# A change to a kernel

A Trainium2 kernel in Tile. Each change is traced through the code before it is run; then its result is given, and at the end why.

## The reference

~~~python
import jax, jax.numpy as jnp
from jax import lax
import numpy as np
D_MODEL = 1024
BATCH = 1
SEQ = 2048
DEPTH = 1
D_MIX = D_MODEL
D_MLSTM = D_MIX // 2
D_POOL = D_MIX - D_MLSTM
N_MLSTM_HEADS = 4
HEAD_DIM = D_MLSTM // N_MLSTM_HEADS
POOL_WINDOWS = (2, 4, 8, 16)
N_POOL_GROUPS = len(POOL_WINDOWS)
POOL_GROUP_DIM = D_POOL // N_POOL_GROUPS
N_DIRS = 2
N_GATE_COLS = N_DIRS * 2 * N_MLSTM_HEADS
D_IN_PROJ = 4 * D_MLSTM + N_GATE_COLS + D_POOL
D_FF = 4 * D_MODEL
CHUNK = 128
EPS = 1e-6
kernel_name = "hybrid_mlstm_pool_adaln_encoder"
def _rmsnorm(x, g):
    xf = x.astype(jnp.float32)
    y = xf * lax.rsqrt(jnp.mean(xf * xf, axis=-1, keepdims=True) + EPS)
    return (y * g.astype(jnp.float32)).astype(x.dtype)
def _modulate(h, shift, scale):
    return h * (1 + scale[:, None, :]) + shift[:, None, :]
def _mlstm_scan(q, k, v, log_i, log_f):
    B, H, S, Dh = q.shape
    nc = S // CHUNK
    def to_chunks(a):
        a = a.reshape((B, H, nc, CHUNK) + a.shape[3:])
        return jnp.moveaxis(a, 2, 0)
    xs = (to_chunks(q), to_chunks(k), to_chunks(v), to_chunks(log_f), to_chunks(log_i))
    tril = jnp.tril(jnp.ones((CHUNK, CHUNK), dtype=bool))
    def step(carry, inp):
        C, n, m = carry
        q_c, k_c, v_c, lf, li = inp
        b = jnp.cumsum(lf, axis=-1)
        d = b[..., :, None] - b[..., None, :] + li[..., None, :]
        d = jnp.where(tril, d, -jnp.inf)
        inter = b + m[..., None]
        m_t = jnp.maximum(inter, jnp.max(d, axis=-1))
        w = jnp.exp(d - m_t[..., None])
        a = jnp.exp(inter - m_t)
        s = jnp.einsum('bhtd,bhsd->bhts', q_c, k_c) * w
        num = (jnp.einsum('bhts,bhse->bhte', s, v_c)
               + a[..., None] * jnp.einsum('bhtd,bhde->bhte', q_c, C))
        den = jnp.sum(s, axis=-1) + a * jnp.einsum('bhtd,bhd->bht', q_c, n)
        h = num / jnp.maximum(jnp.abs(den), jnp.exp(-m_t))[..., None]
        b_last = b[..., -1]
        g = b_last[..., None] - b + li
        m_new = jnp.maximum(b_last + m, jnp.max(g, axis=-1))
        decay = jnp.exp(b_last + m - m_new)
        wk = jnp.exp(g - m_new[..., None])
        C_new = decay[..., None, None] * C + jnp.einsum('bhs,bhsd,bhse->bhde', wk, k_c, v_c)
        n_new = decay[..., None] * n + jnp.einsum('bhs,bhsd->bhd', wk, k_c)
        return (C_new, n_new, m_new), h
    init = (jnp.zeros((B, H, Dh, Dh), jnp.float32),
            jnp.zeros((B, H, Dh), jnp.float32),
            jnp.zeros((B, H), jnp.float32))
    _, hs = lax.scan(step, init, xs)
    return jnp.moveaxis(hs, 0, 2).reshape(B, H, S, Dh)
def _multiscale_pool(u, w_pool, pool_scale):
    B, S, _ = u.shape
    uf = u.astype(jnp.float32).reshape(B, S, N_POOL_GROUPS, POOL_GROUP_DIM)
    prefix = jnp.concatenate([jnp.zeros_like(uf[:, :1]), jnp.cumsum(uf, axis=1)], axis=1)
    t = jnp.arange(S)
    means = []
    for gi, win in enumerate(POOL_WINDOWS):
        lo = jnp.clip(t - win // 2, 0, S)
        hi = jnp.clip(t + win // 2, 0, S)
        p = prefix[:, :, gi]
        cnt = (hi - lo).astype(jnp.float32)
        means.append((p[:, hi] - p[:, lo]) / cnt[None, :, None])
    pooled = jnp.stack(means, axis=2)
    mixed = (pooled - uf).astype(u.dtype)
    y = jnp.einsum('bsgc,gce->bsge', mixed, w_pool).reshape(B, S, D_POOL)
    return y * pool_scale
def _mixer(h, w_in, b_igate, b_fgate, g_head, w_pool, pool_scale, w_out):
    B, S, _ = h.shape
    H = N_MLSTM_HEADS
    proj = jnp.einsum('bsd,dp->bsp', h, w_in)
    cuts = [D_MLSTM, 2 * D_MLSTM, 3 * D_MLSTM, 4 * D_MLSTM, 4 * D_MLSTM + N_GATE_COLS]
    q, k, v, o, gates, u = jnp.split(proj, cuts, axis=-1)
    def heads(a):
        return a.reshape(B, S, H, HEAD_DIM).transpose(0, 2, 1, 3).astype(jnp.float32)
    qh = heads(q) * (HEAD_DIM ** -0.5)
    kh = heads(k)
    vh = heads(v)
    gates = gates.astype(jnp.float32).reshape(B, S, N_DIRS, 2, H).transpose(2, 3, 0, 4, 1)
    log_i = gates[:, 0] + b_igate.astype(jnp.float32)[:, None, :, None]
    log_f = jax.nn.log_sigmoid(gates[:, 1] + b_fgate.astype(jnp.float32)[:, None, :, None])
    def flip(a):
        return jnp.flip(a, axis=2)
    h_fwd = _mlstm_scan(qh, kh, vh, log_i[0], log_f[0])
    h_bwd = flip(_mlstm_scan(flip(qh), flip(kh), flip(vh), flip(log_i[1]), flip(log_f[1])))
    hm = h_fwd + h_bwd
    hm = hm * lax.rsqrt(jnp.mean(hm * hm, axis=-1, keepdims=True) + EPS)
    hm = hm * g_head.astype(jnp.float32).reshape(H, 1, HEAD_DIM)
    hm = hm.transpose(0, 2, 1, 3).reshape(B, S, D_MLSTM)
    y_a = (jax.nn.sigmoid(o.astype(jnp.float32)) * hm).astype(h.dtype)
    y_b = _multiscale_pool(u, w_pool, pool_scale)
    y = jnp.concatenate([y_a, y_b], axis=-1)
    return jnp.einsum('bsm,md->bsd', y, w_out)
def setup_inputs(seed: int = 0) -> dict:
    key = jax.random.key(seed)
    ks = jax.random.split(key, 17)
    f32 = jnp.float32
    H = N_MLSTM_HEADS
    def nrm(k, shape, scale):
        return jax.random.normal(k, shape, f32) * scale
    x = nrm(ks[0], (BATCH, SEQ, D_MODEL), 1.0)
    c = nrm(ks[1], (BATCH, D_MODEL), 1.0)
    w_ada = nrm(ks[2], (DEPTH, D_MODEL, 6 * D_MODEL), D_MODEL ** -0.5)
    b_ada = nrm(ks[3], (DEPTH, 6 * D_MODEL), 0.02)
    g_mix = 1.0 + nrm(ks[4], (DEPTH, D_MODEL), 0.05)
    w_in = nrm(ks[5], (DEPTH, D_MODEL, D_IN_PROJ), D_MODEL ** -0.5)
    b_igate = nrm(ks[6], (DEPTH, N_DIRS, H), 0.1)
    b_fgate = (jnp.broadcast_to(jnp.linspace(3.0, 6.0, H, dtype=f32), (DEPTH, N_DIRS, H))
               + nrm(ks[7], (DEPTH, N_DIRS, H), 0.1))
    g_head = 1.0 + nrm(ks[8], (DEPTH, D_MLSTM), 0.05)
    w_pool = nrm(ks[9], (DEPTH, N_POOL_GROUPS, POOL_GROUP_DIM, POOL_GROUP_DIM), POOL_GROUP_DIM ** -0.5)
    pool_scale = 1.0 + nrm(ks[10], (DEPTH, D_POOL), 0.1)
    w_out = nrm(ks[11], (DEPTH, D_MIX, D_MODEL), D_MIX ** -0.5)
    g_ffn = 1.0 + nrm(ks[12], (DEPTH, D_MODEL), 0.05)
    w_ff1 = nrm(ks[13], (DEPTH, D_MODEL, D_FF), D_MODEL ** -0.5)
    w_ff2 = nrm(ks[14], (DEPTH, D_FF, D_MODEL), D_FF ** -0.5)
    g_final = 1.0 + nrm(ks[15], (D_MODEL,), 0.05)
    return {"x": x, "c": c, "w_ada": w_ada, "b_ada": b_ada, "g_mix": g_mix, "w_in": w_in,
            "b_igate": b_igate, "b_fgate": b_fgate, "g_head": g_head, "w_pool": w_pool,
            "pool_scale": pool_scale, "w_out": w_out, "g_ffn": g_ffn, "w_ff1": w_ff1,
            "w_ff2": w_ff2, "g_final": g_final}
def reference(x, c, w_ada, b_ada, g_mix, w_in, b_igate, b_fgate, g_head, w_pool,
              pool_scale, w_out, g_ffn, w_ff1, w_ff2, g_final):
    c_act = jax.nn.silu(c)
    for l in range(DEPTH):
        mod = c_act @ w_ada[l] + b_ada[l]
        sh1, sc1, gt1, sh2, sc2, gt2 = jnp.split(mod, 6, axis=-1)
        h = _modulate(_rmsnorm(x, g_mix[l]), sh1, sc1)
        x = x + gt1[:, None, :] * _mixer(h, w_in[l], b_igate[l], b_fgate[l], g_head[l],
                                         w_pool[l], pool_scale[l], w_out[l])
        h = _modulate(_rmsnorm(x, g_ffn[l]), sh2, sc2)
        a = jnp.square(jax.nn.relu(jnp.einsum('bsd,df->bsf', h, w_ff1[l])))
        x = x + gt2[:, None, :] * jnp.einsum('bsf,fd->bsd', a, w_ff2[l])
    return _rmsnorm(x, g_final)
_drawn_inputs = setup_inputs
def setup_inputs(seed=0):
    import zlib
    import numpy as np
    out = dict(_drawn_inputs(seed))
    spreads = {}
    factors = {'b_igate': 8.0, 'g_head': 5.602}
    for name, (base, spread) in spreads.items():
        noise = np.random.default_rng([zlib.crc32(name.encode()), seed]).standard_normal(out[name].shape)
        drawn = base * np.exp(spread * noise) if base else spread * noise
        out[name] = __import__('jax').numpy.asarray(drawn.astype(out[name].dtype))
    for name, factor in factors.items():
        out[name] = (out[name] * factor).astype(out[name].dtype)
    return out
~~~

## The kernel

This version passes the check below. Parts that the changes do not touch are left out, as marked.

~~~python
from contextlib import ExitStack
import concourse.bass as bass
import concourse.tile as tile
from concourse import mybir
from concourse.masks import make_identity
from concourse._compat import with_exitstack
F32 = mybir.dt.float32
F32R = mybir.dt.float32r
BF16 = mybir.dt.bfloat16
AF = mybir.ActivationFunctionType
ALU = mybir.AluOpType
PSUM = bass.MemoryType.PSUM
DRAM = bass.MemoryType.DRAM
P = 128
D = 1024
T = 2048
KT = D // P
NT = T // P
NB = T // 512
H = 4
DFF = 4096
NF = DFF // P
EPS = 1e-6
WIN = (2, 4, 8, 16)
NEG = -1.0e30
EVERY = 2
MODS = (range(16, 20), range(20, 28), range(28, 38), range(38, 48))
VG = 272
@with_exitstack
def block_kernel(ctx, tc, x, x_t, cb, w_ada, b_ada, g_mix, g_ffn, g_head, p_scale, w_col, w_vg,
                 w_v2, w_o, w_1, w_2, w_pool, b_gate, edge, g_fin, out):
    nc = tc.nc
# ... lines 33 to 43 stand in the diff
    def evt(name):
        return wp.tile([P, 516], F32, tag="ev", name=name, bufs=3)
    def mm(name):
        return psA.tile([P, 512], F32, tag="mm", name=name)
    def tp(name):
        return psA.tile([P, 512], F32, tag="tp", name=name)
    ident = const.tile([P, P], F32, name="ident")
    make_identity(nc, ident)
    ones = const.tile([P, P], F32, name="ones")
    gp.memset(ones, 1.0)
    mhalf = const.tile([P, 4], F32, name="mhalf")
    gp.memset(mhalf, -0.5)
    def small(name, src, n):
        t = const.tile([P, n], F32, name=name)
        dma(t, src)
        return t
    c_bc = wp.tile([P, D], F32, tag="bc", name="c_bc", bufs=1)
    c_row = raw("c_row")[0:1]
    dma(c_row, cb)
    bada = small("bada", b_ada, 48)
    gmix = small("gmix", g_mix, KT)
    mod = const.tile([P, 48], F32, name="mod")
    s1 = const.tile([P, KT], F32, name="s1")
    s2 = const.tile([P, KT], F32, name="s2")
    G2 = const.tile([P, 2, P], F32, name="G2")
    rstd2 = const.tile([P, NT], F32, name="rstd2")
    def late_consts():
        return (small("gffn", g_ffn, KT), small("ghead", g_head, H), small("pscale", p_scale, 4),
                small("bgate", b_gate, 2))
    qk_d = [[dram.tile([P, 2, 512], F32, name=f"qkd{h}_{b}") for b in range(NB)] for h in range(H)]
    kw_d = [[dram.tile([P, 4, P], F32, name=f"kwd{h}_{b}") for b in range(NB)] for h in range(H)]
    v_d = [dram.tile([H, P, 4, 129], F32, name=f"vd{b}") for b in range(NB)]
    o_d = [dram.tile([P, H, 512], F32, name=f"od{b}") for b in range(NB)]
    hm_d = [dram.tile([P, H, 512], F32, name=f"hmd{b}") for b in range(NB)]
    yb_d = [dram.tile([P, 4, 512], F32, name=f"ybd{b}") for b in range(NB)]
# ... lines 79 to 85 stand in the diff
        dma(w, w_ada[j])
        ve.scalar_tensor_tensor(w, w, 1.0, c_bc, ALU.mult, ALU.mult, accum_out=mod[:, j:j + 1])
        ve.tensor_tensor(mod[:, j:j + 1], mod[:, j:j + 1], bada[:, j:j + 1], ALU.add)
    def rstd_of(dst, ss, n):
        m = dst.shape[1]
        gp.tensor_scalar(dst, ss, 1.0 / n, EPS, ALU.mult, ALU.add)
        gp.tensor_tensor(dst, dst, mhalf[:, :m], ALU.pow)
    Hh, Hl = [None] * NB, [None] * NB
    with tc.tile_pool(name="pv", bufs=1) as pv, tc.tile_pool(name="psV", bufs=2, space=PSUM) as psV:
        sgc = pv.tile([P, D], F32, tag="xt", name="sgc", bufs=4)
        for n in range(2):
            q = slice(512 * n, 512 * n + 512)
            ps = tp(f"c{n}")
            pe.matmul(ps, ones[0:1, :], c_row[:, q], start=True, stop=True)
            sc.activation(sgc[:, q], ps, AF.Sigmoid)
            ve.tensor_tensor(c_bc[:, q], ps, sgc[:, q], ALU.mult)
        def stats(i, t):
            ss = rstd2[:, i:i + 1]
            junk = evt(f"jk{i}").bitcast(BF16)
            sc.activation(junk[:, :D], t, AF.Square, accum_out=ss)
            rstd_of(ss, ss, D)
# ... lines 107 to 113 stand in the diff
                t = pv.tile([P, D], F32, tag="xt", name=f"xt{i}", bufs=4)
                dma(t, x[i * P:(i + 1) * P, :])
                ts.append(t)
            for i in range(4):
                ve.tensor_scalar(ts[i], ts[i], stats(i, ts[i]), None, ALU.mult)
            h_tiles(0)
            return ts
        def later_block(b):
            dg = evt(f"dg{b}")[:, :512].rearrange("p (j n) -> p j n", j=4)
            for j in range(4):
                i = 4 * b + j
                t = raw(f"xs{i}")
                dma(t, x[i * P:(i + 1) * P, :])
                ve.tensor_scalar(dg[:, j], ident, stats(i, t), None, ALU.mult)
            h_tiles(b)
            xk = []
            for q in range(4):
                t = pv.tile([P, 2, 512], F32, tag="xt", name=f"xk{b}_{q}", bufs=4)
                dma(t, x_t[b, 2 * q:2 * q + 2].rearrange("a p n -> p a n"))
# ... lines 133 to 139 left out
        def split_k(b, k, src):
            hf = pv.tile([P, 512], F32, tag="hf", name=f"hf{b}_{k}", bufs=2)
            sc.activation(hf, src, AF.Identity, bias=mod[:, k:k + 1], scale=s1[:, k:k + 1])
            sc.copy(Hh[b][:, k, :], hf)
            ve.tensor_tensor(Hl[b][:, k, :], hf, asf(Hh[b][:, k, :]), ALU.subtract)
# ... lines 145 to 149 left out
        def norm_later(b, rb, xk, k):
            ve.tensor_tensor(xk[k], xk[k], rb, ALU.mult)
            split_k(b, k, xk[k])
        vgh, vgl, v2h, v2l = [], [], [], []
        def vg_weights():
            for p2 in range(KT // 2):
                r = raw(f"vg{p2}", 2 * VG).rearrange("p (a n) -> p a n", a=2)
                dma(r, w_vg[:, 2 * p2:2 * p2 + 2, :])
                hh = pv.tile([P, 2, VG], F32R, name=f"vgh{p2}")
                hl = pv.tile([P, 2, VG], F32R, name=f"vgl{p2}")
                sc.copy(hh, r)
                ve.tensor_tensor(hl, r, asf(hh), ALU.subtract)
                vgh.extend((hh[:, 0], hh[:, 1]))
                vgl.extend((hl[:, 0], hl[:, 1]))
            for p4 in range(KT // 4):
                r = raw(f"v2{p4}").rearrange("p (a n) -> p a n", a=4)
                dma(r, w_v2[:, 4 * p4:4 * p4 + 4, :])
                hh = wp.tile([P, 4, 256], F32R, tag="whi", name=f"v2h{p4}")
                hl = wp.tile([P, 4, 256], F32R, tag="wlo", name=f"v2l{p4}")
                sc.copy(hh, r)
                gp.tensor_tensor(hl, r, asf(hh), ALU.subtract)
                v2h.extend(hh[:, a] for a in range(4))
                v2l.extend(hl[:, a] for a in range(4))
        vacc = {}
        def vg_mm(i, k):
            b, j = divmod(i, 4)
            if k == 0 and i == 2:
                vacc[i] = (mm(f"vgp{i}"), mm(f"v2p{i}"))
            elif k == 0 and i == 3:
                vacc[i] = (tp(f"vgp{i}"), psV.tile([P, 512], F32, tag="v2", name=f"v2p{i}"))
            elif k == 0:
# ... lines 181 to 183 left out
            hh, hl = Hh[b][:, k, j * P:(j + 1) * P], Hl[b][:, k, j * P:(j + 1) * P]
            st, en = k == 0, k == KT - 1
            pe.matmul(pa[:, :VG], hh, vgh[k], start=st, stop=False)
            pe.matmul(pb[:, :256], hh, v2h[k], start=st, stop=False)
            pe.matmul(pa[:, :VG], hh, vgl[k], start=False, stop=False)
            pe.matmul(pb[:, :256], hh, v2l[k], start=False, stop=False)
            pe.matmul(pa[:, :VG], hl, vgh[k], start=False, stop=en)
            pe.matmul(pb[:, :256], hl, v2h[k], start=False, stop=en)
        def vg_out(i):
            b, j = divmod(i, 4)
            pa, pb = vacc.pop(i)
            g = G2.rearrange("p w (d h c) -> p d w h c", d=2, h=H)[:, :, :, :, i]
            ve.tensor_copy(g, pa[:, 0:16].rearrange("p (d w h) -> p d w h", d=2, w=2))
            vt = evt(f"vt{i}").rearrange("p (h e) -> p h e", h=H)
            sc.copy(vt[:, 0:2, 0:P], pa[:, 16:VG].rearrange("p (h e) -> p h e", h=2))
            ve.tensor_copy(vt[:, 2:4, 0:P], pb[:, 0:256].rearrange("p (h e) -> p h e", h=2))
            gp.memset(vt[:, :, P:P + 1], 1.0)
            dma(v_d[b][:, :, j, :].rearrange("h p e -> p h e"), vt)
        for k in range(KT):
            if k % 2 == 0:
                ada = big.tile([P, 4, D], F32, tag="big", name=f"ada_{k}")
# ... lines 205 to 211 left out
            ve.scalar_tensor_tensor(s1[:, k:k + 1], mod[:, 8 + k:9 + k], 1.0, gmix[:, k:k + 1],
                                    ALU.add, ALU.mult)
            norm_first(ts, k)
        for b in range(NB):
            if b + 1 < NB:
                dg, xk = later_block(b + 1)
            for j in range(4):
                for k in range(KT):
                    vg_mm(4 * b + j, k)
                    if j == 0 and k == 5 and b + 1 < NB:
                        rb = rms_rows(b + 1, dg)
                        for q in range(KT):
                            norm_later(b + 1, rb, xk, q)
                vg_out(4 * b + j)
    gstack = ExitStack()
    gc = gstack.enter_context(tc.tile_pool(name="gc", bufs=1))
# ... lines 228 to 231 left out
    def gate_rows(pg):
# ... lines 233 to 235 left out
        ps = tp("gT")
        pe.transpose(ps[:, 0:P], G2[:, 0], ident)
        pe.transpose(ps[:, P:2 * P], G2[:, 1], ident)
        ve.tensor_scalar(li, ps[:, 0:P], bgate[:, 0:1], None, ALU.add)
        ve.tensor_scalar(lf, ps[:, P:2 * P], bgate[:, 1:2], None, ALU.add)
        sc.activation(t0, lf, AF.Abs)
        sc.activation(t0, t0, AF.Exp, scale=-1.0)
        sc.activation(t0, t0, AF.Ln, bias=1.0)
        ve.scalar_tensor_tensor(lf, lf, 0.0, t0, ALU.min, ALU.subtract)
# ... lines 245 to 255 left out
        ps = tp("gL")
# ... lines 257 to 272 left out
        ps = tp("gM")
# ... lines 274 to 287 left out
        sc.activation(a, u, AF.Exp, bias=mp)
# ... lines 289 to 291 left out
        sc.activation(wk, v, AF.Exp, bias=ul)
        sc.activation(m_, m_, AF.Exp, scale=-1.0)
# ... lines 294 to 296 left out
        ps = tp("gC")
# ... lines 298 to 306 left out
        ps = tp("gD")
        pe.matmul(ps[:, 0:P], ones, dd, start=True, stop=True)
        ve.tensor_copy(decb, ps[:, 0:P])
    def col_weights(ci):
        r = raw(f"wr{ci}").rearrange("p (k n) -> p k n", k=KT)
        dma(r, w_col[ci])
        hh = wp.tile([P, KT, P], F32R, tag="whi", name=f"wh{ci}")
        hl = wp.tile([P, KT, P], F32R, tag="wlo", name=f"wl{ci}")
# ... lines 315 to 317 left out
    def col_mm(ci, b, w):
        hh, hl = w
        ps = mm(f"c{ci}_{b}")
# ... lines 321 to 329 left out
    with tc.tile_pool(name="pu", bufs=2) as pu, tc.tile_pool(name="psU", bufs=2, space=PSUM) as psU:
# ... lines 331 to 387 left out
    with tc.tile_pool(name="ps_", bufs=2) as sp, tc.tile_pool(name="psS", bufs=1, space=PSUM) as psS:
# ... lines 389 to 454 left out
        def scan(h, Cb):
            X = {}
            def s0(c):
                b, j = divmod(c, 4)
                if c % 2 == 0:
                    sl = slice(j * P, (j + 2) * P)
                    q2 = sp.tile([P, 2, 2 * P], F32, tag="q2", name=f"q2{h}_{c}")
                    dma(q2, qk_d[h][b][:, :, sl])
                    w2 = sp.tile([P, 2, P], F32, tag="w2", name=f"w2{h}_{c}")
                    dma(w2, kw_d[h][b][:, j:j + 2, :])
                    v2 = sp.tile([P, 2, 129], F32, tag="v2", name=f"v2{h}_{c}")
                    dma(v2, v_d[b][h, :, j:j + 2, :])
                    for a in range(2):
                        t = slice(a * P, (a + 1) * P)
                        X[c + a] = dict(q=q2[:, 0, t], k=q2[:, 1, t], w=w2[:, a], v=v2[:, a])
                ua = sp.tile([P, 2, 2, P], F32, tag="ua", name=f"ua{h}_{c}", bufs=4)
                r0 = h * NT + c
                dma(ua.rearrange("p a d n -> p (a d n)"),
                    ua_d[r0:r0 + 1].rearrange("r a d n -> r (a d n)").broadcast_to([P, 4 * P]))
                X[c].update(W=ua[:, 0], A=ua[:, 1])
            def s1(c):
                x_ = X[c]
                W, A = x_["W"], x_["A"]
                r0 = h * NT + c
                gp.affine_select(W[:, 0], W[:, 0], pattern=[[1, P]], compare_op=ALU.is_ge, fill=NEG,
                                 base=0, channel_multiplier=-1)
                gp.affine_select(W[:, 1], W[:, 1], pattern=[[-1, P]], compare_op=ALU.is_ge, fill=NEG,
                                 base=0, channel_multiplier=1)
                sc.activation(W[:, 0], W[:, 0], AF.Exp, bias=vcol[:, r0:r0 + 1])
                sc.activation(W[:, 1], W[:, 1], AF.Exp, bias=vcol[:, 64 + r0:65 + r0])
                S = psS.tile([P, 512], F32, tag="S", name=f"S{h}_{c}")
                pe.matmul(S[:, 0:P], x_["k"], x_["q"], start=True, stop=True)
                ve.tensor_tensor(W, W, S[:, 0:P].unsqueeze(1).broadcast_to([P, 2, P]), ALU.mult)
                ve.tensor_tensor(A, A, x_["q"].unsqueeze(1).broadcast_to([P, 2, P]), ALU.mult)
            def s2(c):
                x_ = X[c]
                W, A, v = x_["W"], x_["A"], x_["v"]
                a = c % 2
                r0 = h * NT + c
                num = psS.tile([P, 2, 256], F32, tag="num", name=f"n{h}_{c}", bufs=2)
                Cf = X.get("C")
                pe.matmul(num[:, 0, 0:129], W[:, 0], v, start=True, stop=c == 0)
                if c > 0:
                    pe.matmul(num[:, 0, 0:129], A[:, 0], Cf, start=False, stop=True)
                pe.matmul(num[:, 1, 0:129], W[:, 1], v, start=True, stop=c == NT - 1)
                if c < NT - 1:
                    pe.matmul(num[:, 1, 0:129], A[:, 1], Cb[c], start=False, stop=True)
# ... lines 502 to 506 left out
                    else:
                        ve.scalar_tensor_tensor(Cn, Cf, decb[:, r0:r0 + 1], kv, ALU.mult, ALU.add)
# ... lines 509 to 512 left out
                ve.scalar_tensor_tensor(den.unsqueeze(2), num[:, :, P:P + 1], -1.0, den.unsqueeze(2),
                                        ALU.mult, ALU.max)
                ve.reciprocal(den, den)
                if a == 0:
                    X["hm"] = sp.tile([P, 2, P], F32, tag="hm", name=f"hm{h}_{c}", bufs=2)
                    X["ss"] = sp.tile([P, 2], F32, tag="ss", name=f"hss{h}_{c}")
                hm, ss = X["hm"], X["ss"]
                ve.tensor_scalar(hm[:, a], num[:, 0, 0:P], den[:, 0:1], None, ALU.mult)
                ve.scalar_tensor_tensor(hm[:, a], num[:, 1, 0:P], den[:, 1:2], hm[:, a], ALU.mult, ALU.add)
                jk = sp.tile([P, P], BF16, tag="jk", name=f"jk{h}_{c}", bufs=1)
                sc.activation(jk, hm[:, a], AF.Square, accum_out=ss[:, a:a + 1])
                if a == 1:
                    rstd_of(ss, ss, P)
                    ve.tensor_tensor(hm, hm, ss.unsqueeze(2).broadcast_to([P, 2, P]), ALU.mult)
                    X[c]["hm"] = hm
            def s3(c):
                b, j = divmod(c, 4)
# ... lines 530 to 533 left out
                if j == 1:
                    X["e"] = sp.tile([P, 512], F32, tag="hme", name=f"hme{h}_{b}", bufs=1)
                e = X["e"]
                sc.mul(e[:, (j - 1) * P:(j + 1) * P], pt[:, 0:2 * P], ghead[:, h:h + 1])
# ... lines 538 to 541 left out
            yield
            s1(0)
            for c in range(NT + 2):
                if c + 2 < NT:
                    s0(c + 2)
                if c + 1 < NT:
                    s1(c + 1)
                yield
                if c < NT:
                    s2(c)
                yield
                if 2 <= c and c % 2 == 1:
                    s3(c - 2)
                yield
        def o_proj(h):
            w = col_weights(8 + h)
            for b in range(NB):
                ps = yield from col_mm(8 + h, b, w)
                e = evt(f"o{h}_{b}")[:, :512]
                sc.copy(e, ps)
                dma(o_d[b][:, h, :], e)
        def chain(*gs):
            for g in gs:
                yield from g
        Cb = [None] * NT
        for _ in qk_proj(0, Cb):
            pass
        for h in range(H):
            Cn = [None] * NT
            if h + 1 < H:
                fill = qk_proj(h + 1, Cn)
            else:
                fill = chain(*(o_proj(i) for i in range(H)))
            n = 0
            for _ in scan(h, Cb):
                n += 1
                if n % EVERY == 0:
                    next(fill, None)
            if h + 1 == H:
                mt = tp("modT")
                pe.transpose(mt[0:48, 0:P], mod, ident)
                me = evt("modTe")
                sc.copy(me[0:48, 0:P], mt[0:48, 0:P])
                dma(mod_d, me[0:48, 0:P])
                gt1 = wp.tile([P, D], F32, tag="bc", name="gt1", bufs=1)
                dma(gt1, mod_row(16))
            for _ in fill:
# ... lines 589 to 595 stand in the diff
                k = 4 * q + r
                pe.transpose(pt[:, r * P:(r + 1) * P], src[:, k * P:(k + 1) * P], ident)
            hf = evt(f"h2f{i}_{q}")[:, :512]
            for r in range(4):
# ... lines 600 to 613 stand in the diff
            hh = big.tile([P, 4, D], F32R, tag="big", name=f"woh{q}")
            hl = big.tile([P, 4, D], F32R, tag="big", name=f"wol{q}")
            for r in range(4):
                w = raw(f"wo{q}_{r}")
                dma(w, w_o[r] if q == 0 else wo_d[r])
                sc.copy(hh[:, r], w)
                ve.tensor_tensor(hl[:, r], w, asf(hh[:, r]), ALU.subtract)
                woh[4 * q + r], wol[4 * q + r] = hh[:, r], hl[:, r]
        Y, XR = {}, {}
        def y_prep(i):
            b, j = divmod(i, 4)
            sl = slice(j * P, (j + 1) * P)
            yh = po.tile([P, KT, P], F32R, tag="yh", name=f"yh{i}")
            yl = po.tile([P, KT, P], F32R, tag="yl", name=f"yl{i}")
            yb = po.tile([P, 4, P], F32, tag="yb", name=f"yb{i}")
            dma(yb, yb_d[b][:, :, sl])
            sc.copy(yh[:, 4:8], yb)
            ve.tensor_tensor(yl[:, 4:8], yb, asf(yh[:, 4:8]), ALU.subtract)
            ob = po.tile([P, 4, P], F32, tag="ob", name=f"ob{i}")
            dma(ob, o_d[b][:, :, sl])
            sc.activation(ob, ob, AF.Sigmoid)
            hb = po.tile([P, 4, P], F32, tag="hb", name=f"hb{i}")
            dma(hb, hm_d[b][:, :, sl])
            ve.tensor_tensor(hb, hb, ob, ALU.mult)
            sc.copy(yh[:, 0:4], hb)
            ve.tensor_tensor(yl[:, 0:4], hb, asf(yh[:, 0:4]), ALU.subtract)
            Y[i] = yh, yl
        def out_mm(i):
            yh, yl = Y.pop(i)
            acc = [psO.tile([P, 512], F32, tag="o", name=f"op{i}_{n}") for n in range(2)]
            for q in range(KT):
                k = (q + 4) % KT
                st, en = q == 0, q == KT - 1
                for n in range(2):
                    pe.matmul(acc[n], yh[:, k], woh[k][:, n * 512:n * 512 + 512], start=st, stop=False)
                for n in range(2):
                    pe.matmul(acc[n], yh[:, k], wol[k][:, n * 512:n * 512 + 512], start=False, stop=False)
                for n in range(2):
                    pe.matmul(acc[n], yl[:, k], woh[k][:, n * 512:n * 512 + 512], start=False, stop=en)
            return acc
        def out_post(i, acc):
            xt = raw(f"xo{i}")
            dma(xt, x[i * P:(i + 1) * P, :])
            xr = po.tile([P, D], F32, tag="xr", name=f"xr{i}")
            for n in range(2):
# ... lines 659 to 670 stand in the diff
            acc = out_mm(i)
# ... lines 672 to 777 stand in the diff
    def cols(v):
        return np.ascontiguousarray(v.reshape(-1, P).T)
    w_in = a["w_in"][0].reshape(KT, P, 2576).transpose(1, 0, 2)
    order = list(range(0, 1024, P)) + list(range(1536, 2048, P)) + list(range(2064, 2576, P))
    edge = np.ones((4, 16), np.float32)
    for g, w in enumerate(WIN):
        h = w // 2
        for t in range(h):
            edge[g, t] = w / (t + h)
        for t in range(8):
            cnt = min(8 - t, h) + h
            edge[g, 8 + t] = w / cnt
    bg = np.stack([np.repeat(a["b_igate"][0].reshape(-1), NT),
                   np.repeat(a["b_fgate"][0].reshape(-1), NT)], axis=1)
    d = {
        "x": a["x"][0],
        "x_t": a["x"][0].T.reshape(KT, P, NB, 512).transpose(2, 0, 1, 3),
        "cb": a["c"],
        "w_ada": a["w_ada"][0].T.reshape(48, P, D),
# ... lines 797 to 804 left out
        "w_o": a["w_out"][0].reshape(KT, P, D),
        "w_1": a["w_ff1"][0].reshape(KT, P, NF, P).transpose(2, 1, 0, 3).reshape(NF, P, D),
        "w_2": a["w_ff2"][0].reshape(NF, P, D),
        "w_pool": a["w_pool"][0].transpose(2, 0, 1),
        "b_gate": bg,
        "edge": np.broadcast_to(edge.reshape(1, 64), (P, 64)),
        "g_fin": a["g_final"].reshape(1, D),
    }
    return {k: np.ascontiguousarray(v, dtype=v.dtype) for k, v in d.items()}
def kernel(**inputs):
# ... lines 815 to 819 left out
    for name, v in _layout({k: np.asarray(v) for k, v in inputs.items()}).items():
        arrays[f"in_{name}"] = v
        args.append(nc.dram_tensor(f"in_{name}", v.shape, mybir.dt.from_np(v.dtype),
                                   kind="ExternalInput").ap())
    args.append(nc.dram_tensor("out_0_dram", _OUT, F32, kind="ExternalOutput").ap())
# ... lines 825 to 827 left out
    return r.results[0]["out_0_dram"].reshape(1, T, D)
~~~

## The check

Each version is built for the chip and then run in the instruction-level simulator with its race detector on. The run must end, and the outputs must be finite and agree with the reference within bounds. A version can fail by a data race, a semaphore race, a deadlock, NaN or inf, wrong values, a read of memory that it has not written, or a refusal by the build. The simulator fills memory that was never written with NaN and refuses most reads of bytes that still belong to an earlier tile. Tile gives a tile its slot at its first write; tiles of one tag take their slots in the order in which the code first writes them, while other ready work may be reordered; a deadlock over slots is found when the kernel is built. The race detector takes semaphore waits and drains, with what follows from them, as order. Queue order serves between TensorE's matmuls and transposes, except in the row-tile case below; on another engine it does not order a compute instruction's write after an earlier compute instruction's read, whatever the distance. It also counts as data races, when nothing orders them, two engines on one PSUM bank and 32-partition quadrant, reads included; two matmuls from different row tiles of one tiling mode into one bank and quadrant; and two Pool instructions in which different Q7 cores both read or both write the same 16 partitions, the cores being counted from each operand's start partition. A wait on an engine's compute instruction covers its earlier compute instructions. Most reads of SBUF or PSUM bytes last written under another tensor's name are refused, padding included.

## Change 1, to the kernel above

~~~diff
--- before.py
+++ after.py
@@ -33,11 +33,13 @@
     ve, sc, gp, pe, dma = nc.vector, nc.scalar, nc.gpsimd, nc.tensor, nc.sync.dma_start
     def asf(ap):
         return ap.bitcast(F32)
+    dram = ctx.enter_context(tc.tile_pool(name="dram", bufs=1, space=DRAM))
     const = ctx.enter_context(tc.tile_pool(name="const", bufs=1))
-    big = ctx.enter_context(tc.tile_pool(name="big", bufs=8))
-    wp = ctx.enter_context(tc.tile_pool(name="wp", bufs=2))
-    dram = ctx.enter_context(tc.tile_pool(name="dram", bufs=1, space=DRAM))
-    psA = ctx.enter_context(tc.tile_pool(name="psA", bufs=2, space=PSUM))
+    big = ctx.enter_context(tc.tile_pool(name="big", bufs=7))
+    mix = ExitStack()
+    big8 = mix.enter_context(tc.tile_pool(name="big8", bufs=1))
+    wp = mix.enter_context(tc.tile_pool(name="wp", bufs=2))
+    psA = mix.enter_context(tc.tile_pool(name="psA", bufs=2, space=PSUM))
     def raw(name, n=D):
         t = wp.tile([P, D], F32, tag="raw", name=name, bufs=3)
         return t[:, :n]
@@ -79,7 +81,11 @@
     ua_d = dram.tile([H * NT, 2, 2, P], F32, name="uad")
     mod_d = dram.tile([48, P], F32, name="modd")
     wo_d = [dram.tile([P, D], F32, name=f"wod{g}") for g in range(4)]
-    x1_d = [dram.tile([P, D], F32, name=f"x1d{i}") for i in range(NT)]
+    xa_d = [[dram.tile([P, 2, D], F32, name=f"xad{c}_{q}") for q in range(8)] for c in range(4)]
+    h2_d = [dram.tile([P, KT, 512], F32, name=f"h2d{b}") for b in range(NB)]
+    th_d = [dram.tile([4, P, 4, 512], F32, name=f"thd{s}") for s in range(2)]
+    tw_d = [dram.tile([7, P, 4, 512], F32, name=f"twd{c}") for c in range(4)]
+    a_d = [[dram.tile([4, P, 7, 4, P], F32, name=f"ad{c}_{s}") for s in range(2)] for c in range(4)]
     def mod_col(j, w=None):
         if w is None:
             w = raw(f"ada{j}")
@@ -107,7 +113,7 @@
             return ss
         def h_tiles(b):
             Hh[b] = big.tile([P, KT, 512], F32R, tag="big", name=f"Hh{b}")
-            Hl[b] = big.tile([P, KT, 512], F32R, tag="big", name=f"Hl{b}")
+            Hl[b] = (big8 if b == NB - 1 else big).tile([P, KT, 512], F32R, tag="big", name=f"Hl{b}")
         def first_block():
             ts = []
             for i in range(4):
@@ -589,7 +595,8 @@
                 pass
             Cb = Cn
     gstack.close()
-    def tile_T(src, i, dst_h, dst_l, j):
+    def tile_T(src, i):
+        b, j = divmod(i, 4)
         for q in range(2):
             pt = tp(f"h2T{i}_{q}")
             for r in range(4):
@@ -600,14 +607,37 @@
                 k = 4 * q + r
                 sc.activation(hf[:, r * P:(r + 1) * P], pt[:, r * P:(r + 1) * P], AF.Identity,
                               bias=mod[:, 24 + k:25 + k], scale=s2[:, k:k + 1])
-            f3 = hf.rearrange("p (r n) -> p r n", r=4)
-            hh = dst_h[:, 4 * q:4 * q + 4, j * P:(j + 1) * P]
-            ve.tensor_copy(hh, f3)
-            ve.tensor_tensor(dst_l[:, 4 * q:4 * q + 4, j * P:(j + 1) * P], f3, asf(hh), ALU.subtract)
-    H2 = {}
-    def h2_tiles(b):
-        H2[b] = (big.tile([P, KT, 512], F32R, tag="big", name=f"H2h{b}"),
-                 big.tile([P, KT, 512], F32R, tag="big", name=f"H2l{b}"))
+            dma(h2_d[b][:, 4 * q:4 * q + 4, j * P:(j + 1) * P], hf.rearrange("p (r n) -> p r n", r=4))
+    BANK = "xywzxwz"
+    NP = len(BANK)
+    def b_sums(load, stores, j4):
+        t = [j4(f"j{n}") for n in range(4)]
+        b11, b12, b21, b22 = t
+        load(t)
+        ve.tensor_tensor(b11, b12, b11, ALU.subtract)
+        ve.tensor_tensor(b12, b22, b12, ALU.subtract)
+        ve.tensor_tensor(b22, b22, b11, ALU.subtract)
+        ve.tensor_tensor(b21, b21, b22, ALU.subtract)
+        for place, n in stores:
+            dma(place, (b11, b22, b12, b21)[n])
+    def h_sums(s, k, j4):
+        lo, hi = h2_d[2 * s], h2_d[2 * s + 1]
+        def load(t):
+            for n, src in enumerate((lo[:, k], hi[:, k], lo[:, 4 + k], hi[:, 4 + k])):
+                dma(t[n], src)
+        b_sums(load, [(th_d[s][n, :, k], n) for n in range(4)], j4)
+    def h_src(s):
+        lo, hi, t = h2_d[2 * s], h2_d[2 * s + 1], th_d[s]
+        return [lo[:, 0:4], t[1], t[2], t[0], lo[:, 4:8], t[3], hi[:, 4:8]]
+    def b_operand(src, name, r4):
+        t = big.tile([P, 2, 4, 512], F32R, tag="big", name=name)
+        for k in range(0, 4, 2):
+            r = r4(f"r{name}_{k}").rearrange("p (k n) -> p k n", k=2)
+            dma(r, src[:, k:k + 2])
+            sc.copy(t[:, 0, k:k + 2], r)
+            ve.tensor_tensor(t[:, 1, k:k + 2], r, asf(t[:, 0, k:k + 2]), ALU.subtract)
+        return t
+    HB = []
     with tc.tile_pool(name="po", bufs=2) as po, tc.tile_pool(name="psO", bufs=4, space=PSUM) as psO:
         woh, wol = {}, {}
         for q in (1, 0):
@@ -659,12 +689,18 @@
                 s_ = slice(n * 512, n * 512 + 512)
                 ve.tensor_tensor(xr[:, s_], acc[n], gt1[:, s_], ALU.mult)
             ve.tensor_tensor(xt, xt, xr, ALU.add)
-            dma(x1_d[i], xt)
+            dma(xa_d[0][4 * (i // 8) + i % 4][:, i // 4 % 2], xt)
             sc.activation(xr, xt, AF.Square, accum_out=rstd2[:, i:i + 1])
             rstd_of(rstd2[:, i:i + 1], rstd2[:, i:i + 1], D)
-            if i < 8:
-                ve.tensor_scalar(xr, xt, rstd2[:, i:i + 1], None, ALU.mult)
+            ve.tensor_scalar(xr, xt, rstd2[:, i:i + 1], None, ALU.mult)
             XR[i] = xr
+        def halves(i):
+            two = {}
+            def j4(name):
+                n = len(two)
+                two[n] = raw(f"{name}s0_{i}") if n % 2 == 0 else two[n - 1]
+                return two[n][:, 512 * (n % 2):512 * (n % 2) + 512]
+            return j4
         y_prep(0)
         y_prep(1)
         for i in range(NT):
@@ -672,106 +708,219 @@
             out_post(i, acc)
             if i + 2 < NT:
                 y_prep(i + 2)
-            if 1 <= i <= 8:
-                b, j = divmod(i - 1, 4)
-                if j == 0:
-                    h2_tiles(b)
-                tile_T(XR[i - 1], i - 1, H2[b][0], H2[b][1], j)
-    gfin = wp.tile([P, D], F32, tag="bc", name="gfin", bufs=1)
-    dma(gfin, g_fin.broadcast_to([P, D]))
-    with tc.tile_pool(name="pf", bufs=1) as pf, tc.tile_pool(name="psF", bufs=4, space=PSUM) as psF:
-        gt2 = pf.tile([P, D], F32, name="gt2")
+            if i:
+                tile_T(XR[i - 1], i - 1)
+            if 9 <= i < 13:
+                h_sums(0, i - 9, halves(i))
+            if i >= 13:
+                HB.append(b_operand(h_src(0)[i - 13], f"hb0_{i - 13}", raw))
+        tile_T(XR[NT - 1], NT - 1)
+    mix.close()
+    with tc.tile_pool(name="pf", bufs=1) as pf, tc.tile_pool(name="psF", bufs=2, space=PSUM) as psF:
+        gt2 = pf.tile([P, D], F32, tag="row", name="gt2")
         dma(gt2, mod_row(40))
-        def ff_weights(src, f, nm, pool, fold):
-            r = raw(f"{nm}r{f}")
-            dma(r, src[f])
-            if fold:
-                gp.tensor_tensor(r, r, gt2, ALU.mult)
-            hh = pool.tile([P, D], F32R, tag="whi", name=f"{nm}h{f}", bufs=2)
-            hl = pool.tile([P, D], F32R, tag="wlo", name=f"{nm}l{f}", bufs=2)
-            sc.copy(hh, r)
-            ve.tensor_tensor(hl, r, asf(hh), ALU.subtract)
+        gfin = None
+        def r4(name):
+            return pf.tile([P, D], F32, tag="r4", name=name, bufs=6)
+        def e2(name):
+            return pf.tile([P, 512], F32, tag="e2", name=name, bufs=8)
+        def j4(name):
+            return pf.tile([P, 512], F32, tag="s2", name=name, bufs=8)
+        def split(src, name):
+            hh = pf.tile([P, 4, P], F32R, tag="ah", name=f"{name}h", bufs=8)
+            hl = pf.tile([P, 4, P], F32R, tag="al", name=f"{name}l", bufs=8)
+            s3 = src.rearrange("p (k n) -> p k n", k=4)
+            sc.copy(hh, s3)
+            ve.tensor_tensor(hl, s3, asf(hh), ALU.subtract)
             return hh, hl
-        def h2_late(i):
-            b, j = divmod(i, 4)
-            if j == 0:
-                h2_tiles(b)
-            xr = raw(f"x1r{i}")
-            dma(xr, x1_d[i])
-            ve.tensor_scalar(xr, xr, rstd2[:, i:i + 1], None, ALU.mult)
-            tile_T(xr, i, H2[b][0], H2[b][1], j)
-        def final(t, dst, parts=1):
-            ss = pf.tile([P, 2], F32, tag="ss", name=f"fss{t}", bufs=2)
-            junk = evt(f"fj{t}").bitcast(BF16)
-            n = D // parts
-            for p in range(parts):
-                sc.activation(junk[:, :n], dst[:, p * n:p * n + n], AF.Square, accum_out=ss[:, p:p + 1])
-            if parts == 2:
-                ve.tensor_tensor(ss[:, 0:1], ss[:, 0:1], ss[:, 1:2], ALU.add)
-            rstd_of(ss[:, 0:1], ss[:, 0:1], D)
-            for p in range(parts):
-                q = slice(p * n, p * n + n)
-                ve.scalar_tensor_tensor(dst[:, q], dst[:, q], ss[:, 0:1], gfin[:, q], ALU.mult, ALU.mult)
-                dma(out[t * P:(t + 1) * P, q], dst[:, q])
-        todo = []
-        NC = NF // 2
-        for sb in range(2):
-            acc = [big.tile([P, 4, D], F32, tag="big", name=f"acc{sb}_{n}") for n in range(2)]
-            for i in range(8):
-                dma(acc[i // 4][:, i % 4], x1_d[8 * sb + i])
-            for fc in range(NC):
-                ah, al = {}, {}
-                w1 = [ff_weights(w_1, 2 * fc + e, f"a{sb}_", wp, False) for e in range(2)]
-                w2 = [ff_weights(w_2, 2 * fc + e, f"b{sb}_", pf, True) for e in range(2)]
-                for b in range(2):
-                    hh, hl = H2[2 * sb + b]
-                    for e in range(2):
-                        wh, wl = (w.rearrange("p (k n) -> p k n", k=KT) for w in w1[e])
-                        ps = mm(f"f{sb}_{fc}_{b}{e}")
-                        for k in range(KT):
-                            pe.matmul(ps, wh[:, k], hh[:, k], start=k == 0, stop=False)
-                            pe.matmul(ps, wh[:, k], hl[:, k], start=False, stop=False)
-                            pe.matmul(ps, wl[:, k], hh[:, k], start=False, stop=k == KT - 1)
-                        t = evt(f"t{sb}_{fc}_{b}{e}")[:, :512]
-                        sc.activation(t, ps, AF.Relu)
-                        ve.scalar_tensor_tensor(t, ps, 0.0, t, ALU.max, ALU.mult)
-                        ah[b, e] = pf.tile([P, 512], F32R, tag=f"ah{b}{e}", name=f"ah{sb}_{fc}_{b}{e}")
-                        al[b, e] = pf.tile([P, 512], F32R, tag=f"al{b}{e}", name=f"al{sb}_{fc}_{b}{e}")
-                        sc.copy(ah[b, e], t)
-                        ve.tensor_tensor(al[b, e], t, asf(ah[b, e]), ALU.subtract)
-                if sb == 0 and 2 <= fc < 6:
-                    h2_late(6 + fc)
-                for i in range(8):
-                    b, j = divmod(i, 4)
-                    sl = slice(j * P, (j + 1) * P)
-                    ps = [psF.tile([P, 512], F32, tag="f2", name=f"g{sb}_{fc}_{i}{n}") for n in range(2)]
-                    last = sb == 1 and fc == NC - 1 and i == 7
-                    for ns in ((0,), (1,)) if last else ((0, 1),):
-                        for e in range(2):
-                            wh, wl = w2[e]
-                            st, en = e == 0, e == 1
-                            for n in ns:
-                                pe.matmul(ps[n], ah[b, e][:, sl], wh[:, n * 512:n * 512 + 512], start=st, stop=False)
-                            for n in ns:
-                                pe.matmul(ps[n], ah[b, e][:, sl], wl[:, n * 512:n * 512 + 512], start=False, stop=False)
-                            for n in ns:
-                                pe.matmul(ps[n], al[b, e][:, sl], wh[:, n * 512:n * 512 + 512], start=False, stop=en)
-                    dst = acc[b][:, j]
-                    urgent = ExitStack()
-                    if last:
-                        urgent.enter_context(tc.high_priority())
-                    for n in range(2):
-                        s_ = slice(n * 512, n * 512 + 512)
-                        ve.tensor_tensor(dst[:, s_], ps[n], dst[:, s_], ALU.add)
-                    if fc == NC - 1 and sb == 0:
-                        if i % 2 == 0:
-                            h2_late(12 + i // 2)
-                        todo.append((i, dst))
-                    elif fc == NC - 1:
-                        final(8 + i, dst, 2 if last else 1)
-                    elif todo and i % 4 == 3:
-                        final(*todo.pop(0))
-                    urgent.close()
+        def product(bank, A, B, start):
+            (ah, al), (bh, bl) = A, (B[:, 0], B[:, 1])
+            for k in range(4):
+                for n, (a, b) in enumerate(((ah, bh), (ah, bl), (al, bh))):
+                    pe.matmul(bank, a[:, k], b[:, k], start=start and k == 0 and n == 0,
+                              stop=k == 3 and n == 2, skip_group_check=not start)
+        def w_sums(c, k):
+            lo, hi = w_2[8 * c + k], w_2[8 * c + 4 + k]
+            def load(t):
+                for n, src in enumerate((lo[:, 0:512], lo[:, 512:], hi[:, 0:512], hi[:, 512:])):
+                    dma(t[n], src)
+                    gp.tensor_tensor(t[n], t[n], gt2[:, 512 * (n % 2):512 * (n % 2) + 512], ALU.mult)
+                for n, place in ((0, 0), (2, 4), (3, 6)):
+                    dma(tw_d[c][place, :, k], t[n])
+            b_sums(load, [(tw_d[c][(3, 1, 2, 5)[n], :, k], n) for n in range(4)], j4)
+        def w_src(c):
+            return [tw_d[c][n] for n in range(NP)]
+        class First:
+            def __init__(self, s, c, i):
+                self.s, self.c, self.i = s, c, i
+                self.name = f"f{s}{c}{i}"
+            def prep(self):
+                n, A = self.name, []
+                self.A = A
+                lo, hi = r4(f"{n}w0"), r4(f"{n}w1")
+                dma(lo, w_1[8 * self.c + self.i])
+                dma(hi, w_1[8 * self.c + 4 + self.i])
+                a11, a12, a21, a22 = lo[:, :512], lo[:, 512:], hi[:, :512], hi[:, 512:]
+                def s_(k):
+                    return pf.tile([P, 512], F32, tag="s2", name=f"{n}s{k}", bufs=8)
+                A.append(split(a11, f"{n}0"))
+                yield
+                s1, s2_ = s_(1), s_(2)
+                ve.tensor_tensor(s1, a21, a22, ALU.add)
+                ve.tensor_tensor(s2_, s1, a11, ALU.subtract)
+                A.append(split(s2_, f"{n}1"))
+                yield
+                s3 = s_(3)
+                ve.tensor_tensor(s3, a11, a21, ALU.subtract)
+                A.append(split(s3, f"{n}2"))
+                yield
+                A.append(split(s1, f"{n}3"))
+                yield
+                A.append(split(a12, f"{n}4"))
+                yield
+                A.append(split(a22, f"{n}5"))
+                yield
+                ve.tensor_tensor(s2_, a12, s2_, ALU.subtract)
+                A.append(split(s2_, f"{n}6"))
+                yield
+            def post(self, p, ps):
+                n = self.name
+                def relu2(dst, src):
+                    sc.activation(dst, src, AF.Relu)
+                    sc.activation(dst, dst, AF.Square)
+                def store(o, t):
+                    dma(a_d[self.c][self.s][:, :, o, self.i, :].rearrange("j p t -> p j t"),
+                        t.rearrange("p (j t) -> p j t", j=4))
+                if p == 0:
+                    self.m1 = e2(f"{n}m")
+                    sc.copy(self.m1, ps)
+                elif p == 1:
+                    self.u2 = e2(f"{n}u")
+                    ve.tensor_tensor(self.u2, ps, self.m1, ALU.add)
+                elif p == 2:
+                    self.u3 = self.m1
+                    ve.tensor_tensor(self.u3, ps, self.u2, ALU.add)
+                elif p == 3:
+                    self.c22 = e2(f"{n}c22")
+                    ve.tensor_tensor(self.c22, ps, self.u3, ALU.add)
+                    relu2(self.c22, self.c22)
+                    store(5, self.c22)
+                elif p == 4:
+                    self.c11 = e2(f"{n}c11")
+                    relu2(self.c11, ps)
+                    store(0, self.c11)
+                elif p == 5:
+                    self.c21 = self.u3
+                    ve.tensor_tensor(self.c21, ps, self.u2, ALU.add)
+                    relu2(self.c21, self.c21)
+                    store(4, self.c21)
+                else:
+                    c12 = self.u2
+                    ve.tensor_tensor(c12, ps, self.u2, ALU.add)
+                    relu2(c12, c12)
+                    t1, t3 = e2(f"{n}t1"), e2(f"{n}t3")
+                    ve.tensor_tensor(t1, c12, self.c22, ALU.add)
+                    store(3, t1)
+                    ve.tensor_tensor(t3, self.c11, c12, ALU.subtract)
+                    store(2, t3)
+                    t2 = c12
+                    ve.tensor_tensor(t2, t1, self.c11, ALU.subtract)
+                    store(1, t2)
+                    t4 = e2(f"{n}t4")
+                    ve.tensor_tensor(t4, self.c21, t2, ALU.subtract)
+                    store(6, t4)
+        class Second:
+            def __init__(self, c, s, j):
+                self.c, self.s, self.j = c, s, j
+                self.q = 4 * s + j
+                self.name = f"g{c}{s}{j}"
+            def prep(self):
+                n, A = self.name, []
+                self.A = A
+                self.acc = [r4(f"{n}acc{h}") for h in range(2)]
+                for p in range(NP):
+                    r = pf.tile([P, 512], F32, tag="s2", name=f"{n}r{p}", bufs=8)
+                    dma(r, a_d[self.c][self.s][self.j, :, p].rearrange("p i t -> p (i t)"))
+                    A.append(split(r, f"{n}{p}"))
+                    if p == 2:
+                        for h in range(2):
+                            dma(self.acc[h], xa_d[self.c][self.q][:, h])
+                    yield
+            def post(self, p, ps):
+                n, acc = self.name, self.acc
+                c11, c12, c21, c22 = (acc[h][:, 512 * g:512 * g + 512] for h in range(2) for g in range(2))
+                def add(dst, src):
+                    ve.tensor_tensor(dst, src, dst, ALU.add)
+                if p == 0:
+                    self.m1 = e2(f"{n}m")
+                    sc.copy(self.m1, ps)
+                elif p == 1:
+                    self.u2 = e2(f"{n}u")
+                    ve.tensor_tensor(self.u2, ps, self.m1, ALU.add)
+                elif p == 2:
+                    self.u3 = self.m1
+                    ve.tensor_tensor(self.u3, ps, self.u2, ALU.add)
+                elif p == 3:
+                    add(self.u3, ps)
+                    add(c21, self.u2)
+                    add(c12, self.u2)
+                    add(c22, self.u3)
+                elif p == 4:
+                    add(c11, ps)
+                elif p == 5:
+                    add(c21, ps)
+                    if self.c == 3:
+                        self.final(1)
+                    else:
+                        dma(xa_d[self.c + 1][self.q][:, 1], acc[1])
+                else:
+                    add(c12, ps)
+                    if self.c == 3:
+                        self.final(0)
+                    else:
+                        dma(xa_d[self.c + 1][self.q][:, 0], acc[0])
+            def final(self, h):
+                dst = self.acc[h]
+                t = 8 * self.s + 4 * h + self.j
+                ss = pf.tile([P, 1], F32, tag="ss", name=f"ss{t}", bufs=2)
+                junk = e2(f"fj{t}").bitcast(BF16)
+                sc.activation(junk, dst, AF.Square, accum_out=ss)
+                rstd_of(ss, ss, D)
+                for g in range(2):
+                    q = slice(512 * g, 512 * g + 512)
+                    ve.scalar_tensor_tensor(dst[:, q], dst[:, q], ss, gfin[:, q], ALU.mult, ALU.mult)
+                    dma(out[t * P:(t + 1) * P, q], dst[:, q])
+        sets = [([First(s, c, i) for c in range(4) for i in range(4)], h_src(s), f"hb{s}") for s in range(2)]
+        sets += [([Second(c, s, j) for s in range(2) for j in range(4)], w_src(c), f"wb{c}") for c in range(4)]
+        jobs = [lambda k=k: h_sums(1, k, j4) for k in range(4)]
+        jobs += [lambda c=c, k=k: w_sums(c, k) for c in range(4) for k in range(4)]
+        quads = [(q, m) for m in range(len(sets)) for q in sets[m][0]]
+        ops = {0: HB}
+        while len(HB) < NP:
+            HB.append(b_operand(sets[0][1][len(HB)], f"hb0_{len(HB)}", r4))
+        for _ in quads[0][0].prep():
+            pass
+        for n, (q, m) in enumerate(quads):
+            if m == 2 and gfin is None:
+                gfin = pf.tile([P, D], F32, tag="row", name="gfin")
+                dma(gfin, g_fin.broadcast_to([P, D]))
+            last = n + 1 < len(quads) and quads[n + 1][1] != m
+            nxt = quads[n + 1][0].prep() if n + 1 < len(quads) else iter(())
+            if last:
+                ops[m + 1] = []
+            for p in range(NP):
+                if p < 4:
+                    ps = psF.tile([P, 512], F32, tag=BANK[p], name=f"{q.name}{BANK[p]}")
+                    q_ps = q.__dict__.setdefault("ps", {})
+                    q_ps[BANK[p]] = ps
+                ps = q.ps[BANK[p]]
+                product(ps, q.A[p], ops[m][p], p < 4)
+                q.post(p, ps)
+                next(nxt, None)
+                if last:
+                    ops[m + 1].append(b_operand(sets[m + 1][1][p], f"{sets[m + 1][2]}_{p}", r4))
+                if p == 3 and jobs and m < 2 and n % 2 == 0 or p == 3 and jobs and n < 4:
+                    jobs.pop(0)()
 _OUT = (T, D)
 def _layout(a):
     import numpy as np
~~~

### Trace

**Step 1. The diff in order.**
- Pools: `big` goes from 8 to 7 slots, a one-slot `big8` appears, and `wp`, `psA` and `big8` move under `mix`, which closes before the feed-forward part.
- DRAM: `x1_d` goes. `xa_d`, `h2_d`, `th_d`, `tw_d` and `a_d` come.
- `h_tiles`: `Hl[3]` moves to `big8`.
- `tile_T` stores to `h2_d` instead of SBUF tiles.
- New helpers: `b_sums`, `h_sums`, `h_src`, `b_operand`.
- `out_post` writes `xa_d[0]` and scales every tile. The `i` loop calls `tile_T`, `h_sums` and `b_operand`.
- The feed-forward part becomes seven block products in PSUM tags `x y w z` (2 slots each), with `First`, `Second`, `sets`, `jobs` and `quads`.

**Step 2. Do seven `big` slots suffice before `pf`?** `Hh[0..3]` and `Hl[0..2]` make 7, and `Hl[3]` has its own slot. The `ada` tiles come before blocks 1 to 3. Later `woh`/`wol` take 4, and `HB` takes one at each of i = 13, 14, 15, making 7. `HB[3..6]` need the `woh`/`wol` slots, free after `out_mm(15)`. Enough.

**Step 3. SBUF in `pf`, in bytes.** `big` is 7*16384 = 114688. `pf` has `row` 4096, `r4` 24576, `e2` 16384, `s2` 16384, `ah` 16384 and `al` 16384, together 94208. The sum is 208896. The printed `const` tiles are 512+512+16+192+32+192+32+32+1024+64+32+16+16+8 = 2680, a little more with padding, and `ss` adds less than 100. The total is about 211.7 thousand against about 208 KiB. It fits, narrowly. PSUM: 4 tags * 2 = 8 banks, and `psA` is closed by then.

**Step 4. The block algebra.** `b_sums` leaves T1 = B12-B11 in `b11`, T3 = B22-B12 in `b12`, T2 = B22-T1 in `b22`, and B21-T2 in `b21`. `h_src` gives B11, T2, T3, T1, B21, B21-T2, B22. `First.prep` gives A11, S2, S3, S1, A12, A22, S4. Bank `x` sums P0 and P4, which is C11. Bank `w` sums P2 and P5, and with `u2` gives C21. Bank `z` sums P3 and P6, and with `u2` gives C12. `c22` takes P3 while `z` holds only that. These are the Winograd identities with the sign carried by B21-T2. `self.u3 = self.m1` overwrites a value that is no longer needed.

For the second product, rows are tokens, so A12 is `c21` and A21 is `c12`. `store` places 0, 1, 2, 3, 4, 5, 6 receive c11, t1-c11, c11-c12, c12+c22, c21, c22, c21-t2, which matches the order of `tw_d` places (B11 at 0, B21 at 4, B22 at 6, sums at 3, 1, 2, 5). The algebra holds.

**Step 5. Accumulating onto a closed bank.** At p = 4, 5, 6 `start` is false for each matmul. The Trainium skill's PSUM page says that the written bits stay set until another `first_mm` over that bank and quadrant, and that reads by other engines leave them alone. Each tag tile holds a whole bank, so P4 adds to P0 as intended. `skip_group_check=not start` is set there.

**Step 6. Are `h2_d` and `th_d` written before their reads?** At i = 8, `tile_T(XR[7], 7)` completes `h2_d[0]` and `h2_d[1]`. `h_sums(0, 0..3)` runs at i = 9..12, and `b_operand` reads `h_src(0)[0..2]` at 13..15. `halves` gives two raw tiles per call, and each half is loaded before use. `h2_d[2]` and `h2_d[3]` finish with `tile_T(XR[15], 15)`. Written in full.

**Step 7. Slots of the operands.** In the last quad of a set, `ops[m + 1][p]` is written after `product` p, the last reader of `ops[m][p]`. A slot is therefore free each time. `ah`/`al` have 8 slots for 7 live operands plus the next one. `e2` has 8 for the 7 tiles of a `First`. `r4` in a last `Second` holds two current `acc`, two next `acc` and two loads, 6 in all. No cycle is seen with slots taken from a free pool.

**Step 8. Do the `jobs` all run before their data is read?** The list has `h_sums(1, k)` for 4 k, then `w_sums(c, k)` for 4*4, so 20 entries. They are popped only at

`if p == 3 and jobs and m < 2 and n % 2 == 0 or p == 3 and jobs and n < 4:`

This is met at most once per quad. `sets[0]` and `sets[1]` have 16 quads each, so m < 2 is n = 0..31. Trips:
- n = 0, 1, 2, 3: four pops, `h_sums(1, 0..3)`. Set 1's operands are loaded at n = 15, so those are in time.
- n = 4, 6, 8, 10: `w_sums(0, 0..3)`.
- n = 12, 14, 16, 18: `w_sums(1, ...)`.
- n = 20, 22, 24, 26: `w_sums(2, ...)`.
- n = 28: `w_sums(3, 0)`. n = 30: `w_sums(3, 1)`.
- n = 32 and on: m ≥ 2 and n ≥ 4, so neither arm holds.

Popped: 16 even n plus n = 1 and 3, so 18 of 20. `w_sums(3, 2)` and `w_sums(3, 3)` stay in the list. Is there a drain after the loop or before `gfin`? The loop ends with `jobs.pop(0)()`, and `_OUT` follows. There is none.

**Step 9. Who else writes those bytes?** `tw_d[3]` is written only in `w_sums`, through `dma(tw_d[c][place, :, k], t[n])` and the `stores`. With c = 3 only k = 0 and 1 are written, in all seven places. k = 2 and 3 are never written.

They are read at the last quad of m = 4: sizes 16+16+8+8+8 make that n = 55. There `b_operand(sets[5][1][p], ...)` loops `for k in range(0, 4, 2)`, and its second trip is `dma(r, src[:, k:k + 2])` with k = 2, i.e. `tw_d[3][p][:, 2:4]`. That is wholly unwritten DRAM at every p, on every schedule. The set of m = 5 then uses it for every output.

**Step 10. Remaining places.** `gfin` shares the single `row` slot with `gt2`, whose last reader is `w_sums(3, 1)` at n = 30, so it is free at m = 2. `xa_d[c+1]` is written in full (both halves) by the previous c before it is read. The `gp` operands are in SBUF only. No earlier failure is visible.

**Step 11. Weighing.** The algebra, slots and banks hold, and the space sum is tight but fits. The certain fault is the count of step 8: two weight jobs never run, and the load of `wb3` operands reads DRAM that was never written. NaN would follow in the outputs, but the unwritten read is met first. The forecast is a read of never-written memory.

Verdict before the run: it reads memory that it has not written, or goes out of bounds (chance of passing: 3 in 100).

### Result

The version produced NaN or inf.

~~~text
NonfiniteError: twd3_188 has 131072 nan elements, 100%
~~~

## Trying a fix

Step 8 found it. `twd3_188` is a tile of `tw_d[3]`, and 131072 = 128 * 2 * 512 elements is one `src[:, 2:4]` load of `b_operand`, wholly NaN. The repair must pop `w_sums(3, 2)` and `w_sums(3, 3)` before set 2 and `gfin` begin.

~~~diff
--- before.py
+++ after.py
@@ -920,5 +920,5 @@
                 if last:
                     ops[m + 1].append(b_operand(sets[m + 1][1][p], f"{sets[m + 1][2]}_{p}", r4))
-                if p == 3 and jobs and m < 2 and n % 2 == 0 or p == 3 and jobs and n < 4:
+                if p == 3 and jobs and m < 2 and n % 2 == 0 or p == 3 and jobs and n < 8:
                     jobs.pop(0)()
 _OUT = (T, D)
~~~

The 16 even n below 32 and n = 1, 3, 5, 7 now give 20 pops for 20 jobs, so `w_sums(3, 3)` runs at n = 30, before `gfin` takes the slot of `gt2`. No tile is added, and the two extra jobs use `s2` as those at n = 1 and 3 do. What remains is a fault in the last set or its `final` that the NaN hid, or a value bound; the algebra of step 4 holds. Chance of passing: 88 in 100.

The patched version passed the check.

The run confirms that 20 pops for 20 jobs end the NaN, and that the hidden last set and its `final` keep within the value bounds; the patched version was not run on a chip. The patch cures the fault: the two jobs now run, and no part of the change is given up. The "must" of the cause is stricter than the fault: the two jobs have to run only before the load at n = 55. Jobs popped at `m == 2` or later would still read `gt2`, whose slot `gfin` shares; that order was not tried. "No tile is added" holds for tags and slots only: each of the two extra jobs takes four more tiles of `s2`.

## Why change 1 failed

The deciding rule is the code's: a buffer needs its writer run, and a list popped inside a loop runs only as many jobs as there are iterations that meet the condition. Before the change the weights went through no job list (`todo` held only calls of `final`) and there was no `tw_d`: `ff_weights` loaded `src[f]`, an input, and for `w_2` folded in `gt2`, in the same iteration as the product that used it, so no weight could be left unwritten. A run on a chip would have the fault as well, since half of each operand in set 5 would hold whatever DRAM contained. This was not run on a chip.

The trace in hindsight. Step 8 decided it, and step 9 carried the two missing jobs to the load at n = 55. Recounted, both hold. The unwritten read that step 11 forecast is the event reported, shown as NaN in the DRAM tile before any output. The check classed it as NaN or inf, not as the read of unwritten memory that the verdict named. The failing run got as far as a read of `tw_d[3]` in the simulator, so the build accepted the space and slots of steps 2, 3 and 7. The algebra of step 4 and the bank accumulation of step 5 are borne out by the pass of the patched version, which differs from the failing one only in the condition.

To carry over. When work is moved into a job list drained by a condition inside a loop, count the iterations that meet the condition against the list's length, and check that each job runs before the first read of what it writes.
